# Placement of the per-expert gate/scale copy (`keep_gate`) in the Scalar engine's MoE unit sequence

A Trainium2 kernel in raw Bass, reviewed for correctness before it was run.

## The reference

~~~python
import jax, jax.numpy as jnp
from jax import lax
import numpy as np
D_MODEL = 1024
BATCH = 1
SEQ = 256
DEPTH = 2
N_MIXERS = 2
MIX_WIDTH = D_MODEL
MEM_TOKENS = 256
MEM_HEADS = 4
MEM_WIDTH = MIX_WIDTH // 4
MEM_HEAD_DIM = MEM_WIDTH // MEM_HEADS
MAIN_WIDTH = MIX_WIDTH - MEM_WIDTH
ML_HEADS = 4
ML_HEAD_DIM = MAIN_WIDTH // ML_HEADS
ML_CHUNK = 64
CONV_WIDTH = 4
MLA_HEADS = 6
MLA_NOPE = 128
MLA_ROPE = 64
MLA_QK = MLA_NOPE + MLA_ROPE
MLA_V = MAIN_WIDTH // MLA_HEADS
Q_LORA = 384
KV_LORA = 128
ROPE_THETA = 10000.0
Q_BLOCK = 128
D_FF = 3584
N_EXPERTS = 8
TOP_K = 2
EPS = 1e-6
ML_IN = 4 * MAIN_WIDTH + 2 * ML_HEADS + MEM_WIDTH
MLA_IN = Q_LORA + KV_LORA + MLA_ROPE + MEM_WIDTH
kernel_name = "hybrid_mlstm_mla_memory_moe"
def split_cols(t, sizes):
    idx = np.cumsum(sizes)[:-1].tolist()
    return jnp.split(t, idx, axis=-1)
def rms_norm(x, g):
    xf = x.astype(jnp.float32)
    y = xf * lax.rsqrt(jnp.mean(xf * xf, axis=-1, keepdims=True) + EPS)
    return (y * g.astype(jnp.float32)).astype(x.dtype)
def swiglu(x, w_gate, w_up, w_down):
    return (jax.nn.silu(x @ w_gate) * (x @ w_up)) @ w_down
def causal_depthwise_conv(u, w):
    C = u.shape[-1]
    return lax.conv_general_dilated(
        u, w[:, None, :].astype(u.dtype), window_strides=(1,),
        padding=[(w.shape[0] - 1, 0)], dimension_numbers=('NWC', 'WIO', 'NWC'),
        feature_group_count=C)
def rope_tail(t, positions):
    half = MLA_ROPE // 2
    inv_freq = ROPE_THETA ** (-jnp.arange(half, dtype=jnp.float32) / half)
    ang = positions.astype(jnp.float32)[..., None] * inv_freq
    cos = jnp.cos(ang)[:, :, None, :]
    sin = jnp.sin(ang)[:, :, None, :]
    t_pass, t_rot = t[..., :-MLA_ROPE], t[..., -MLA_ROPE:]
    x1 = t_rot[..., :half].astype(jnp.float32)
    x2 = t_rot[..., half:].astype(jnp.float32)
    rot = jnp.concatenate([x1 * cos - x2 * sin, x2 * cos + x1 * sin], axis=-1).astype(t.dtype)
    return jnp.concatenate([t_pass, rot], axis=-1)
def memory_attention(mq, mem_k, mem_v, q_gain, k_gain):
    B, S, _ = mq.shape
    q = rms_norm(mq.reshape(B, S, MEM_HEADS, MEM_HEAD_DIM), q_gain)
    k = rms_norm(mem_k, k_gain)
    s = jnp.einsum('bshd,bmhd->bhsm', q, k).astype(jnp.float32) * MEM_HEAD_DIM ** -0.5
    p = jax.nn.softmax(s, axis=-1).astype(mem_v.dtype)
    return jnp.einsum('bhsm,bmhd->bshd', p, mem_v).reshape(B, S, MEM_WIDTH)
def mlstm_chunkwise(q, k, v, i_pre, log_f):
    B, S, H, Dh = q.shape
    L = ML_CHUNK
    NC = S // L
    f32 = jnp.float32
    def chunks(t):
        t = t.astype(f32).reshape((B, NC, L, H) + t.shape[3:])
        return jnp.moveaxis(t, (1, 3), (0, 2))
    xs = (chunks(q), chunks(k) * Dh ** -0.5, chunks(v), chunks(i_pre), chunks(log_f))
    causal = jnp.tril(jnp.ones((L, L), dtype=bool))
    def step(carry, inp):
        C, n, m = carry
        qc, kc, vc, ig, lf = inp
        b = jnp.cumsum(lf, axis=-1)
        log_d = jnp.where(causal, b[..., :, None] - b[..., None, :] + ig[..., None, :], -jnp.inf)
        inter = b + m[..., None]
        m_row = jnp.maximum(inter, jnp.max(log_d, axis=-1))
        d = jnp.exp(log_d - m_row[..., None])
        s_inter = jnp.exp(inter - m_row)
        qk = jnp.einsum('bhld,bhsd->bhls', qc, kc) * d
        num = jnp.einsum('bhls,bhsd->bhld', qk, vc) + s_inter[..., None] * jnp.einsum('bhvk,bhlk->bhlv', C, qc)
        den = jnp.sum(qk, axis=-1) + s_inter * jnp.einsum('bhk,bhlk->bhl', n, qc)
        h = num / jnp.maximum(jnp.abs(den), jnp.exp(-m_row))[..., None]
        b_last = b[..., -1]
        g = b_last[..., None] - b + ig
        m_new = jnp.maximum(b_last + m, jnp.max(g, axis=-1))
        w = jnp.exp(g - m_new[..., None])
        decay = jnp.exp(b_last + m - m_new)
        C_new = decay[..., None, None] * C + jnp.einsum('bhs,bhsv,bhsk->bhvk', w, vc, kc)
        n_new = decay[..., None] * n + jnp.einsum('bhs,bhsk->bhk', w, kc)
        return (C_new, n_new, m_new), h
    init = (jnp.zeros((B, H, Dh, Dh), f32), jnp.zeros((B, H, Dh), f32), jnp.zeros((B, H), f32))
    _, hs = lax.scan(step, init, xs)
    return jnp.moveaxis(hs, (0, 2), (1, 3)).reshape(B, S, H, Dh).astype(q.dtype)
def causal_block_attention(q, k, v):
    B, S, H, Dq = q.shape
    qh = q.transpose(0, 2, 1, 3)
    kh = k.transpose(0, 2, 1, 3)
    vh = v.transpose(0, 2, 1, 3)
    kpos = jnp.arange(S)
    scale = Dq ** -0.5
    def block(i):
        start = i * Q_BLOCK
        qb = lax.dynamic_slice_in_dim(qh, start, Q_BLOCK, axis=2)
        s = jnp.einsum('bhqd,bhkd->bhqk', qb, kh).astype(jnp.float32) * scale
        qpos = start + jnp.arange(Q_BLOCK)
        s = jnp.where(kpos[None, :] <= qpos[:, None], s, -jnp.inf)
        p = jax.nn.softmax(s, axis=-1).astype(vh.dtype)
        return jnp.einsum('bhqk,bhkd->bqhd', p, vh)
    out = lax.map(block, jnp.arange(S // Q_BLOCK))
    return jnp.moveaxis(out, 0, 1).reshape(B, S, H, v.shape[-1])
def mlstm_layer(xn, mem_k, mem_v, w_in, conv_w, b_i, b_f, h_norm, mq_norm, mk_norm, w_out):
    B, S, _ = xn.shape
    qk, v, o, ig, fg, mq = split_cols(xn @ w_in, [2 * MAIN_WIDTH, MAIN_WIDTH, MAIN_WIDTH, ML_HEADS, ML_HEADS, MEM_WIDTH])
    qk = jax.nn.silu(causal_depthwise_conv(qk, conv_w))
    q, k = jnp.split(qk, 2, axis=-1)
    heads = lambda t: t.reshape(B, S, ML_HEADS, ML_HEAD_DIM)
    i_pre = (ig + b_i).astype(jnp.float32)
    log_f = jax.nn.log_sigmoid((fg + b_f).astype(jnp.float32))
    h_tilde = mlstm_chunkwise(heads(q), heads(k), heads(v), i_pre, log_f)
    h = rms_norm(h_tilde, h_norm) * jax.nn.sigmoid(heads(o))
    y_mem = memory_attention(mq, mem_k, mem_v, mq_norm, mk_norm)
    return jnp.concatenate([h.reshape(B, S, MAIN_WIDTH), y_mem], axis=-1) @ w_out
def mla_layer(xn, positions, mem_k, mem_v, w_in, cq_norm, ckv_norm, w_uq, w_ukv, q_norm, k_norm, mq_norm, mk_norm, w_out):
    B, S, _ = xn.shape
    c_q, c_kv, k_r, mq = split_cols(xn @ w_in, [Q_LORA, KV_LORA, MLA_ROPE, MEM_WIDTH])
    q = (rms_norm(c_q, cq_norm) @ w_uq).reshape(B, S, MLA_HEADS, MLA_QK)
    kv = (rms_norm(c_kv, ckv_norm) @ w_ukv).reshape(B, S, MLA_HEADS, MLA_NOPE + MLA_V)
    k_nope, v = jnp.split(kv, [MLA_NOPE], axis=-1)
    k = jnp.concatenate([k_nope, jnp.broadcast_to(k_r[:, :, None, :], (B, S, MLA_HEADS, MLA_ROPE))], axis=-1)
    q = rope_tail(rms_norm(q, q_norm), positions)
    k = rope_tail(rms_norm(k, k_norm), positions)
    o = causal_block_attention(q, k, v)
    y_mem = memory_attention(mq, mem_k, mem_v, mq_norm, mk_norm)
    return jnp.concatenate([o.reshape(B, S, MAIN_WIDTH), y_mem], axis=-1) @ w_out
def moe_swiglu(xn, w_router, we_gate, we_up, we_down):
    logits = (xn @ w_router).astype(jnp.float32)
    top_v, top_i = lax.top_k(logits, TOP_K)
    top_w = jax.nn.softmax(top_v, axis=-1)
    gates = jnp.sum(jax.nn.one_hot(top_i, N_EXPERTS, dtype=jnp.float32) * top_w[..., None], axis=-2)
    y = jnp.zeros_like(xn)
    for e in range(N_EXPERTS):
        y = y + gates[..., e:e + 1].astype(xn.dtype) * swiglu(xn, we_gate[e], we_up[e], we_down[e])
    return y
def setup_inputs(seed: int = 0) -> dict:
    key = jax.random.key(seed)
    ks = iter(jax.random.split(key, 48))
    f32 = jnp.float32
    nrm = lambda shape, fan_in: jax.random.normal(next(ks), shape, f32) * fan_in ** -0.5
    gain = lambda n: 1.0 + 0.02 * jax.random.normal(next(ks), (n,), f32)
    x = jax.random.normal(next(ks), (BATCH, SEQ, D_MODEL), f32)
    mem = jax.random.normal(next(ks), (BATCH, MEM_TOKENS, D_MODEL), f32)
    offset = jax.random.randint(next(ks), (BATCH, 1), 0, 1024, dtype=jnp.int32)
    positions = offset + jnp.arange(SEQ, dtype=jnp.int32)[None, :]
    return {
        "x": x, "mem": mem, "positions": positions,
        "mem_norm": gain(D_MODEL), "w_mem_kv": nrm((D_MODEL, 2 * MEM_WIDTH), D_MODEL),
        "ln_mix0": gain(D_MODEL), "w_in0": nrm((D_MODEL, ML_IN), D_MODEL),
        "conv_w0": nrm((CONV_WIDTH, 2 * MAIN_WIDTH), CONV_WIDTH),
        "b_i0": 0.1 * jax.random.normal(next(ks), (ML_HEADS,), f32),
        "b_f0": 3.0 + 0.1 * jax.random.normal(next(ks), (ML_HEADS,), f32),
        "h_norm0": gain(ML_HEAD_DIM), "mq_norm0": gain(MEM_HEAD_DIM), "mk_norm0": gain(MEM_HEAD_DIM),
        "w_out0": nrm((MIX_WIDTH, D_MODEL), MIX_WIDTH),
        "ln_ffn0": gain(D_MODEL), "w_gate0": nrm((D_MODEL, D_FF), D_MODEL),
        "w_up0": nrm((D_MODEL, D_FF), D_MODEL), "w_down0": nrm((D_FF, D_MODEL), D_FF),
        "ln_mix1": gain(D_MODEL), "w_in1": nrm((D_MODEL, MLA_IN), D_MODEL),
        "cq_norm1": gain(Q_LORA), "ckv_norm1": gain(KV_LORA),
        "w_uq1": nrm((Q_LORA, MLA_HEADS * MLA_QK), Q_LORA),
        "w_ukv1": nrm((KV_LORA, MLA_HEADS * (MLA_NOPE + MLA_V)), KV_LORA),
        "q_norm1": gain(MLA_QK), "k_norm1": gain(MLA_QK),
        "mq_norm1": gain(MEM_HEAD_DIM), "mk_norm1": gain(MEM_HEAD_DIM),
        "w_out1": nrm((MIX_WIDTH, D_MODEL), MIX_WIDTH),
        "ln_ffn1": gain(D_MODEL), "w_router1": nrm((D_MODEL, N_EXPERTS), D_MODEL),
        "we_gate1": nrm((N_EXPERTS, D_MODEL, D_FF), D_MODEL),
        "we_up1": nrm((N_EXPERTS, D_MODEL, D_FF), D_MODEL),
        "we_down1": nrm((N_EXPERTS, D_FF, D_MODEL), D_FF),
    }
def reference(x, mem, positions, mem_norm, w_mem_kv,
              ln_mix0, w_in0, conv_w0, b_i0, b_f0, h_norm0, mq_norm0, mk_norm0, w_out0,
              ln_ffn0, w_gate0, w_up0, w_down0,
              ln_mix1, w_in1, cq_norm1, ckv_norm1, w_uq1, w_ukv1, q_norm1, k_norm1, mq_norm1, mk_norm1, w_out1,
              ln_ffn1, w_router1, we_gate1, we_up1, we_down1):
    B, M, _ = mem.shape
    mem_k, mem_v = jnp.split(rms_norm(mem, mem_norm) @ w_mem_kv, 2, axis=-1)
    mem_k = mem_k.reshape(B, M, MEM_HEADS, MEM_HEAD_DIM)
    mem_v = mem_v.reshape(B, M, MEM_HEADS, MEM_HEAD_DIM)
    h = x
    for layer in range(DEPTH):
        if layer % N_MIXERS == 0:
            h = h + mlstm_layer(rms_norm(h, ln_mix0), mem_k, mem_v, w_in0, conv_w0, b_i0, b_f0,
                                h_norm0, mq_norm0, mk_norm0, w_out0)
        else:
            h = h + mla_layer(rms_norm(h, ln_mix1), positions, mem_k, mem_v, w_in1, cq_norm1, ckv_norm1,
                              w_uq1, w_ukv1, q_norm1, k_norm1, mq_norm1, mk_norm1, w_out1)
        if layer % 2 == 0:
            h = h + swiglu(rms_norm(h, ln_ffn0), w_gate0, w_up0, w_down0)
        else:
            h = h + moe_swiglu(rms_norm(h, ln_ffn1), w_router1, we_gate1, we_up1, we_down1)
    return h
_drawn_inputs = setup_inputs
def setup_inputs(seed=0):
    import zlib
    import numpy as np
    out = dict(_drawn_inputs(seed))
    spreads = {}
    factors = {'mem_norm': 3.296,
     'b_i0': 64.0,
     'mq_norm0': 8.0,
     'mk_norm0': 4.388,
     'ln_mix1': 3.004,
     'cq_norm1': 4.691,
     'ckv_norm1': 3.122,
     'q_norm1': 2.763,
     'k_norm1': 4.873,
     'mq_norm1': 8.0,
     'mk_norm1': 8.0,
     'ln_ffn1': 4.959}
    for name, (base, spread) in spreads.items():
        noise = np.random.default_rng([zlib.crc32(name.encode()), seed]).standard_normal(out[name].shape)
        drawn = base * np.exp(spread * noise) if base else spread * noise
        out[name] = __import__('jax').numpy.asarray(drawn.astype(out[name].dtype))
    for name, factor in factors.items():
        out[name] = (out[name] * factor).astype(out[name].dtype)
    return out
~~~

## The kernel before

This version deadlocked:

~~~text
DeadlockException: Deadlock detected!
simulate(): machine quiescent with 24 timeline(s) still parked — deadlock:
  core 0 I-3423: parked on DeviceAcquire { device: Engine { engine: PE, component: WAIT_STAGE }, role: OTHER, parts: DeviceParts { mask: 65535, mode: 0 } }
  core 0 I-3423: parked on SemWait { wait: SyncWait { sync_type: semaphore, id: 107, ant_name: Some("lo_ready"), wait_mode: sem_ge_reg, wait_value: None, wait_reg: Some("PE_tmp_3420") }, receive_overhead_ns: 29 }
  core 0 I-3424: parked on DeviceAcquire { device: Engine { engine: PE, component: WAIT_STAGE }, role: OTHER, parts: DeviceParts { mask: 65535, mode: 0 } }
  core 0 I-3425: parked on DeviceAcquire { device: Engine { engine: PE, component: WAIT_STAGE }, role: OTHER, parts: DeviceParts { mask: 65535, mode: 0 } }
  core 0 I-3426: parked on DeviceAcquire { device: Engine { engine: PE, component: WAIT_STAGE }, role: OTHER, parts: DeviceParts { mask: 65535, mode: 0 } }
  core 0 I-3427: parked on DeviceAcquire { device: Engine { engine: PE, component: WAIT_STAGE }, role: OTHER, parts: DeviceParts { mask: 65535, mode: 0 } }
  core 0 I-3428: parked on DeviceAcquire { device: Engine { engine: PE, component: WAIT_STAGE }, role: OTHER, parts: DeviceParts { mask: 65535, mode: 0 } }
  core 0 I-3430: parked on DeviceAcquire { device: Engine { engine: PE, component: WAIT_STAGE }, role: OTHER, parts: DeviceParts { mask: 65535, mode: 0 } }
[cut]
~~~

Parts that the change does not touch are left out, as marked.

~~~python
from contextlib import ExitStack
import concourse.bass as bass
from concourse import mybir
F32 = mybir.dt.float32
F32R = mybir.dt.float32r
I32 = mybir.dt.int32
ALU = mybir.AluOpType
ACT = mybir.ActivationFunctionType
AX = mybir.AxisListType.X
P = 128
EPS = 1e-6
ROPE_THETA = 10000.0
NEG = -1e30
TWO_PI = (201 / 32, 2029 / 2**20, 3.0199159819e-07)
INV_2PI = 0.15915494309189535
HALF_PI = 1.5707963267948966
PI_BOUND = 3.1415925
MAGIC = 1.5 * 2**23
RSQRT_BITS = float(0x5F3759DF)
RAW_SLOTS = 6
SPLIT_SLOTS = 6
CHUNK = 2048
PIECE = CHUNK // 2
# ... lines 24 to 31 left out
):
    _, S, D = x.shape
    TB = S // P
    KD = D // P
    MH = 4
    MEMW = w_mem_kv.shape[1] // 2
    MD = MEMW // MH
    MAIN = D - MEMW
    LH = b_i0.shape[0]
    LD = MAIN // LH
    QKB = 2 * MAIN // P
    QB = 384 // P
    TAPS = conv_w0.shape[0]
    NOPE = 128
    ROPE = MD
    HALF = ROPE // 2
    QKD = q_norm1.shape[0]
    AH = w_uq1.shape[1] // QKD
    VD = MAIN // AH
    QL = w_uq1.shape[0]
    NE = w_router1.shape[1]
    FF = w_gate0.shape[1]
    FC = 512
    NF = FF // FC
    FB = FC // P
    NU_MAX = 3
    UNITS = NE + NU_MAX
    assert (S, D, MD, LD, AH, QL) == (256, 1024, 64, 192, 6, 384) and FF % FC == 0
    with ExitStack() as ctx:
        sem_of = {}
        def sem(name):
            if name not in sem_of:
                sem_of[name] = ctx.enter_context(nc.semaphore(name))
            return sem_of[name]
        def sb(name, shape, dt=F32, scope=ctx):
            return scope.enter_context(nc.sbuf_tensor(name, shape, dt))
        B = [ctx.enter_context(nc.psum_tensor(f"bank{i}", [P, 512], F32)) for i in range(8)]
# ... lines 69 to 108 left out
        G_QN, G_KN, G_MQ, G_MK = at, at + 1, (at + 2, at + 3), (at + 4, at + 5)
        G = {name: a for name, (a, _) in rows.items()}
# ... lines 111 to 168 left out
        x_rows = nc.dram_tensor("x_rows", [S + P, D], F32, kind="Internal").ap()
        h_rows = nc.dram_tensor("h_rows", [S + P, D], F32, kind="Internal").ap()
# ... lines 171 to 186 left out
        C_MEM = k_halves(w_mem_kv, 0, 2 * MEMW)[0]
        C_GM = k_halves(w_in0, 4 * MAIN, 2 * LH + MEMW)[0]
        C_QK = len(chunks)
        for t in range(8):
            k_halves(w_in0, t * 384, 384)
        C_V = C_QK + 8
# ... lines 193 to 195 left out
        C_FFN = len(chunks)
        FFN_CHUNKS = 6 * NF
# ... lines 198 to 202 left out
        C_UQ = C_IN1 + len(chunks)
        for t in range(3):
            add_chunk((QL // P, 384), w_uq1.rearrange("(k p) n -> p k n", p=P)[:, :, 384 * t:384 * t + 384])
        C_UKV = C_IN1 + len(chunks)
# ... lines 207 to 211 left out
        C_MOE = C_IN1 + len(chunks)
        sizes = {i: s for i, (s, _) in enumerate(first)} | {C_IN1 + i: s for i, (s, _) in enumerate(chunks)}
        straight = {i: v for i, (_, v) in enumerate(first)} | {C_IN1 + i: v for i, (_, v) in enumerate(chunks)}
        UP, DOWN = (KD // 2, FC), (2, D)
# ... lines 216 to 226 left out
        TERMS = ((0, 0), (0, 1), (1, 0))
# ... lines 228 to 230 left out
        F = lambda ap: ap.bitcast(F32)
        raw_here = [sem(f"raw_here{i}") for i in range(RAW_SLOTS)]
        hi_ready, lo_ready, piece_used = sem("hi_ready"), sem("lo_ready"), sem("piece_used")
        N_ROW_DMAS = len(rows) + 2 + 4 + 1
# ... lines 235 to 884 left out
        def _(act):
# ... lines 886 to 1023 left out
            gates_out(0)
            splits_to(2 * C_OUT0 + 1)
            act.wait_ge(sem("mnum_psum"), LH)
            for hd in range(LH):
                for t in range(TB):
                    c = t * LH + hd
                    ins = act.activation(flat3(decay[:, :, :])[:, c * LD:(c + 1) * LD], B[hd][:, t * S:t * S + LD],
                                         ACT.Square, accum_out=stat[:, 0, c:c + 1])
                ins.then_inc(sem("head_sumsq"), 1)
            splits_to(2 * C_OUT0 + 3)
            gates_out(1)
            high_T(KD, 8, None)
            splits_to(2 * C_OUT0 + 7)
            act.wait_ge(sem("angles_ready"), 1)
            act.activation(sin[:, :, :], angle[:, 2, :, :], ACT.Sin).then_inc(sem("rope_ready"), 1)
            act.activation(cos[:, :, :], angle[:, 3, :, :], ACT.Sin).then_inc(sem("rope_ready"), 1)
            splits_to(2 * C_FFN + 3)
            norm_rows(("tile_evacuated", (copied(TILE_OUT0),) * TB))
            high_T(KD, 12, G["ffn0"])
            def silu_gate(c, more, n):
                act.wait_ge(piece_used, 2 * (c + more))
                if not isinstance(n, int) or n > 0:
                    act.wait_ge(sem("act_done"), n)
                for b in range(2):
                    ins = act.activation(silu_g[:, b * 512:(b + 1) * 512], B[b][:, :], ACT.Silu)
                ins.then_inc(sem("silu_done"), 1)
            def high_act(c, more, n):
                act.wait_ge(sem("act_done"), n + 1)
                act.wait_ge(piece_used, 2 * (c + more))
                act.activation(aT_hi[:, :, :].rearrange("p q s -> p (q s)"), act_f[:, :], ACT.Copy).then_inc(
                    sem("aT_hi_ready"), 1)
            def ffn_body(i, next_shape):
                c, more = C_FFN + 4, 6 * i
                def pieces(a, b):
                    for j in range(a, b):
                        split_high(2 * c + j, DOWN if 8 <= j < 12 else UP if j < 8 else next_shape, more, i)
                pieces(4, 6)
                high_act(c, more, i)
                pieces(6, 9)
                silu_gate(c + 2, more, i + 1)
                pieces(9, 16)
            p0 = 2 * C_FFN
            for j in (4, 5):
                split_high(p0 + j, UP)
            silu_gate(C_FFN + 2, 0, 0)
            for j in range(6, 12):
                split_high(p0 + j, UP)
            with act.Fori(0, NF - 2) as i:
                ffn_body(i, UP)
            ffn_body(NF - 2, DOWN)
            act.wait_ge(piece_used, 2 * (C_FFN + 40))
            for b in range(2):
                act.wait_ge(sem("act_done" if b else "act_half"), NF if b else 1)
                act.activation(aT_hi[:, 2 * b:2 * b + 2, :].rearrange("p q s -> p (q s)"), act_f[:, b * 512:(b + 1) * 512],
                               ACT.Copy).then_inc(sem("aT_hi_half"), 1)
            done[0] = 2 * C_IN1
            splits_to(2 * C_IN1 + 1)
            norm_rows(("half_added", (1, 2)))
            high_T(KD, 16, G["mix1"])
            splits_to(2 * C_IN1 + 7)
            act.wait_ge(piece_used, 2 * (C_IN1 + 2))
            act.wait_ge(sem("mix1_scale"), 1)
            for tb in range(TB):
                ins = act.activation(c1[:, tb, :], tile_bank(TILE_IN1, tb)[:, :], ACT.Copy,
                                     scale=stat[:, 4, 36 + tb:37 + tb])
            ins.then_inc(sem("tile_evacuated"), 1)
            act.wait_ge(sem("tile_evacuated"), copied(TILE_IN1))
            for n, cols in enumerate((slice(0, QL), slice(QL, QL + P))):
                for tb in range(TB):
                    act.activation(scr[:, 2 * n + tb, 0:cols.stop - cols.start], c1[:, tb, cols],
                                   ACT.Square, accum_out=stat[:, 0, 24 + 2 * n + tb:25 + 2 * n + tb]).then_inc(
                        sem("lora_sumsq"), 1)
            splits_to(2 * C_UQ + 1)
            high_T(4, 20, G["cq"])
            splits_to(2 * C_UQ + 3)
            act.wait_ge(piece_used, 2 * (C_IN1 + 4))
            for tb in range(TB):
                ins = act.activation(c2[:, tb, :], tile_bank(TILE_IN1 + 1, tb)[:, 0:320], ACT.Copy,
                                     scale=stat[:, 4, 36 + tb:37 + tb])
            ins.then_inc(sem("tile_evacuated"), 1)
            splits_to(2 * C_UQ + 5)
            act.wait_ge(sem("lora_sumsq"), 4)
            H12 = TB * AH
            def uq_out(t):
                whole(C_UQ + t + 1)
                act.wait_ge(sem("lora_scale"), 1)
                for tb in range(TB):
                    ins = act.activation(qS[:, tb, 2 * t:2 * t + 2, :].rearrange("p h d -> p (h d)"),
                                         tile_bank(TILE_IN1 + 2 + t, tb)[:, 0:384], ACT.Copy,
                                         scale=stat[:, 4, 24 + tb:25 + tb])
                ins.then_inc(sem("tile_evacuated"), 1)
                act.wait_ge(sem("tile_evacuated"), copied(TILE_IN1 + 2 + t))
                for tb in range(TB):
                    for hd in (2 * t, 2 * t + 1):
                        c = tb * AH + hd
                        act.activation(scr[:, hd, tb * QKD:(tb + 1) * QKD], qS[:, tb, hd, :], ACT.Square,
                                       accum_out=stat[:, 0, c:c + 1]).then_inc(sem("qk_sumsq"), 1)
            def ukv_out(t):
                whole(C_UKV + t + 1)
                for tb in range(TB):
                    src = tile_bank(TILE_IN1 + 5 + t, tb)[:, :].rearrange("p (h d) -> p h d", h=2)
                    act.activation(kS[:, tb, 2 * t:2 * t + 2, :], src[:, :, 0:NOPE], ACT.Copy,
                                   scale=stat[:, 4, 26 + tb:27 + tb])
                    ins = act.activation(vS[:, tb, 2 * t:2 * t + 2, :], src[:, :, NOPE:], ACT.Copy,
                                         scale=stat[:, 4, 26 + tb:27 + tb])
                ins.then_inc(sem("tile_evacuated"), 1)
                act.wait_ge(sem("tile_evacuated"), copied(TILE_IN1 + 5 + t))
                for tb in range(TB):
                    for hd in (2 * t, 2 * t + 1):
                        c = H12 + tb * AH + hd
                        act.activation(kT[:, hd, tb * P:(tb + 1) * P], kS[:, tb, hd, :], ACT.Square,
                                       accum_out=stat[:, 0, c:c + 1]).then_inc(sem("qk_sumsq"), 1)
            for t in range(3):
                uq_out(t)
                splits_to(2 * (C_UKV + t) + 1)
            for t in range(3):
                ukv_out(t)
            def turned(dst, src, n, **kw):
                act.wait_ge(sem("headsT_psum"), n)
                act.activation(dst, src, ACT.Copy, **kw).then_inc(sem("headsT_ready"), 1)
            two = lambda ap: ap.rearrange("p h s -> p (h s)")
            for b in range(3):
                turned(two(qT[:, 2 * b:2 * b + 2, :]), B[4 + b][:, :], b + 1, scale=small[:, 60:61])
            turned(two(qrT[:, 0:2, :]), B[7][:, :], 4)
            turned(qrT[:, 2, :], B[4][:, 0:S], 5)
            mem_exps(1)
            act.wait_ge(sem("qk_sumsq"), 2 * H12)
            for b in range(3):
                turned(two(kT[:, 2 * b:2 * b + 2, :]), B[5 + b][:, :], 6 + b)
            turned(two(krT[:, 0:2, :]), B[4][:, :], 9)
            turned(krT[:, 2, :], B[5][:, 0:S], 10)
            mem_turned(1, pmT_1)
            splits_to(2 * C_OUT1 + 1)
            def probs_turned(hd):
                act.wait_ge(sem("pT_psum"), hd + 1)
                act.activation(pT[:, hd, :], B[4 + hd % 4][:, 0:384], ACT.Copy).then_inc(sem("pT_ready"), 1)
            def probs_exp(hd):
                act.wait_ge(sem("score_bias"), hd + 1)
                for t in range(TB):
                    c = t * AH + hd
                    part_s = scr[:, hd, 0:P] if t == 0 else scr[:, hd, P:P + S]
                    ins = act.activation(part_s, part_s, ACT.Exp, bias=small[:, 12 + c:13 + c], scale=small[:, c:c + 1],
                                         accum_out=small[:, 24 + c:25 + c])
                ins.then_inc(sem("probs_exp"), 1)
            probs_exp(0)
            probs_exp(1)
            probs_exp(2)
            probs_turned(0)
            splits_to(2 * C_OUT1 + 2)
            probs_exp(3)
            high_T(2, 22, None, bank0=3, k0=6)
            probs_turned(1)
            splits_to(2 * C_OUT1 + 3)
            probs_exp(4)
            probs_turned(2)
            high_T(2, 23, None, bank0=2)
            probs_exp(5)
            probs_turned(3)
            probs_turned(4)
            high_T(2, 24, None, bank0=3, k0=2)
            splits_to(2 * C_OUT1 + 5)
            probs_turned(5)
            high_T(2, 25, None, bank0=0, k0=4)
            splits_to(2 * (C_MOE + 1) + 1)
            act.wait_ge(sem("tile_evacuated"), copied(TILE_OUT1))
            for t in range(TB):
                sumsq(h[:, t, 0:512], 2 * t, xr[:, t, 0:512]).then_inc(sem("sumsq_ready"), 1)
            for t in range(TB):
                act.wait_ge(sem("router_psum"), 2 * t + 1)
                act.activation((act_f, silu_g)[t][:, 0:512], B[2 * t][:, :], ACT.Copy).then_inc(sem("router_first"), 1)
            for t in range(TB):
                act.wait_ge(sem("rows_added"), 2 * TB + t + 1)
                sumsq(h[:, t, 512:1024], 2 * t + 1, xr[:, t, 512:1024]).then_inc(sem("sumsq_ready"), 1)
            act.wait_ge(sem("sumsq_ready"), 8 * TB)
            for t in range(TB):
                act.activation(xr[:, t, :], h[:, t, :], ACT.Copy).then_inc(sem("rows_kept"), 1)
            def gathered(u):
                for b in range(2):
                    act.wait_ge(sem("gather_psum"), 2 * u + b + 1)
                    for kk in range(4):
                        k = 4 * b + kk
                        ins = act.activation(xT_hi[:, k, 0:P], B[b][:, kk * P:(kk + 1) * P], ACT.Copy,
                                             scale=gains[:, G["ffn1"] + k:G["ffn1"] + k + 1])
                    ins.then_inc(sem("gather_hi"), 1)
            def e_silu(c, more, n):
                act.wait_ge(piece_used, 2 * (c + more))
                if n is not None:
                    act.wait_ge(sem("eact_done"), n)
                act.activation(silu_g[:, 0:FC], B[0][:, :], ACT.Silu, scale=gslot[:, 1:2]).then_inc(sem("esilu_done"), 1)
            def e_high(n):
                act.wait_ge(sem("eaT_psum"), n + 1)
                act.activation(aT_hi[:, :, 0:P], B[2][:, :].rearrange("p (q s) -> p q s", q=FB), ACT.Copy).then_inc(
                    sem("eaT_hi"), 1)
            def keep_gate(u):
                act.wait_ge(sem("slots_known"), u + 1)
                act.activation(gslot[:, :], slot[:, 0:2], ACT.Copy).then_inc(sem("turned"), 1)
            def unit(u, last=False):
                more, lap, n0, p0 = FFN_CHUNKS * u, NF * u, NF * u, 2 * C_MOE
                for j in (4, 5):
                    split_high(p0 + j, UP, more, lap)
                e_silu(C_MOE + 2, more, None)
                for j in (6, 7):
                    split_high(p0 + j, UP, more, lap)
                for j in range(8, 12):
                    split_high(p0 + j, UP, more, lap)
                def e_step(i, next_shape):
                    c, m, lp = C_MOE + 4, more + 6 * i, lap + i
                    def pieces(a, b):
                        for j in range(a, b):
                            split_high(2 * c + j, DOWN if 8 <= j < 12 else UP if j < 8 else next_shape, m, lp)
                    pieces(4, 9)
                    e_high(n0 + i)
                    e_silu(c + 2, m, n0 + i + 1)
                    pieces(9, 16)
                with act.Fori(0, NF - 2) as i:
                    e_step(i, UP)
                e_step(NF - 2, DOWN)
                e_high(n0 + NF - 1)
                if not last:
                    for j in (0, 1):
                        split_high(p0 + 2 * FFN_CHUNKS + j, UP, more, lap)
                    gathered(u + 1)
                    for j in (2, 3):
                        split_high(p0 + 2 * FFN_CHUNKS + j, UP, more, lap)
                if last:
                    act.wait_ge(sem("rows_turned"), u - (NE - 1) + 1)
                    act.activation(onehotT[:, :], B[3][:, 0:S], ACT.Copy).then_inc(sem("onehotT_ready"), 1)
                act.wait_ge(piece_used, 2 * (C_MOE + FFN_CHUNKS + more))
                if not last:
                    act.wait_ge(sem("scattered"), 16 * u + 32)
                for half in range(2):
                    act.activation((ys_hi if last else y_out)[:, half * 512:(half + 1) * 512], B[4 + half][:, :], ACT.Copy,
                                   scale=gslot[:, 0:1]).then_inc(sem("ys_hi" if last else "y_scaled"), 1)
                if not last:
                    act.wait_ge(sem("y_scaled"), 2 * u + 2)
                    keep_gate(u + 1)
            gathered(0)
            act.wait_ge(sem("top_diff"), 1)
            act.activation(rt[:, 8, :, 0:1], rt[:, 7, :, 0:1], ACT.Exp).then_inc(sem("top_exp"), 1)
            act.activation(small[:, 63:64], iota[:, 0:1], ACT.Silu)
            keep_gate(0)
            with act.Fori(0, NE - 1) as u:
                unit(u)
            unit(NE - 1, last=True)
            act.wait_ge(sem("units_known"), 1)
            for j in range(NU_MAX):
                n_over = act.value_load(unit_i[0:1, 3:4], min_val=0, max_val=NU_MAX)
                with act.If(n_over > j):
                    for i in range(4):
                        split_high(2 * C_MOE + i, UP, FFN_CHUNKS * (NE + j), NF * (NE + j))
                    gathered(NE + j)
                    act.wait_ge(sem("ys_hi"), 2 * j + 2)
                    keep_gate(NE + j)
                    unit(NE + j, last=True)
        @block.vector
        def _(dve):
            steps = [0]
            def step(ins):
                steps[0] += 1
                ins.then_inc(sem("dve_step"), 1)
            def settle():
                dve.wait_ge(sem("dve_step"), steps[0])
            def chain(ins):
                step(ins)
                settle()
            done = [0]
            def split_low(p, shape, more=0):
                c, half = p // 2, p % 2
                dve.wait_ge(hi_ready, p + 1 + 2 * more)
                dve.tensor_tensor(split_piece(w_lo, c, shape, half), raw_piece(c, shape, half),
                                  F(split_piece(w_hi, c, shape, half)), ALU.subtract).then_inc(lo_ready, 1)
            def splits_to(p):
                while done[0] <= p:
                    split_low(done[0], shape_of(done[0] // 2))
                    done[0] += 1
            def variance(n, width, c0=0):
                chain(dve.tensor_scalar(stat[:, 1, c0:c0 + n], stat[:, 0, c0:c0 + n], 1.0 / width, EPS, ALU.mult, ALU.add))
            def rsqrt(n, c0=0):
                v, t, r = stat[:, 1, c0:c0 + n], stat[:, 2, c0:c0 + n], stat[:, 4, c0:c0 + n]
                chain(dve.tensor_scalar(t.bitcast(I32), v.bitcast(I32), 1, None, ALU.logical_shift_right))
                chain(dve.tensor_scalar(r.bitcast(I32), t.bitcast(I32), -1.0, RSQRT_BITS, ALU.mult, ALU.add))
                for i in range(3):
                    chain(dve.tensor_tensor(t, r, r, ALU.mult))
                    chain(dve.scalar_tensor_tensor(out=t, in0=t, scalar=0.25 ** i, in1=v, op0=ALU.mult, op1=ALU.mult))
                    chain(dve.scalar_tensor_tensor(out=r, in0=t, scalar=-3.0, in1=r, op0=ALU.add, op1=ALU.mult))
                chain(dve.tensor_scalar(r, r, -0.125, None, ALU.mult))
            sums = [2 * TB]
            def norm_rows():
                sums[0] += 2 * TB
                dve.wait_ge(sem("sumsq_ready"), sums[0])
                chain(dve.tensor_reduce(stat[:, 3, 0:TB], stat[:, 0, 0:2 * TB].rearrange("p (t a) -> p t a", t=TB), AX, ALU.add))
                chain(dve.tensor_scalar(stat[:, 1, 0:TB], stat[:, 3, 0:TB], 1.0 / D, EPS, ALU.mult, ALU.add))
                rsqrt(TB)
                for t in range(TB):
                    dve.tensor_scalar(xr[:, t, :], h[:, t, :], stat[:, 4, t:t + 1], None, ALU.mult).then_inc(
                        sem("rows_normed"), 1)
            def low_T(nk, base, gain, bank0=0, k0=0):
                for b in range(nk // 2):
                    dve.wait_ge(sem("xT_hi_ready"), base + b + 1)
                    for kk in range(2):
                        k = 2 * b + kk
                        ins = dve.scalar_tensor_tensor(
                            out=xT_lo[:, k0 + k, :], in0=B[bank0 + b][:, kk * S:(kk + 1) * S],
                            scalar=1.0 if gain is None else gains[:, gain + k:gain + k + 1],
                            in1=F(xT_hi[:, k0 + k, :]), op0=ALU.mult, op1=ALU.subtract)
                    ins.then_inc(sem("xT_ready"), 1)
            for n in range(2):
                dve.wait_ge(sem("sumsq_ready"), TB * (n + 1))
                variance(TB, D, n * TB)
                rsqrt(TB, n * TB)
                for t in range(TB):
                    src, dst = (mem_rows[t], mem_rows[t]) if n == 0 else (h[:, t, :], xr[:, t, :])
                    dve.tensor_scalar(dst, src, stat[:, 4, n * TB + t:n * TB + t + 1], None, ALU.mult).then_inc(
                        sem("rows_normed"), 1)
            dve.wait_ge(sem("gains_ready"), 2)
            low_T(KD, 0, G["mem"])
            splits_to(2 * C_GM + 1)
            low_T(KD, 4, G["mix0"], bank0=4)
            splits_to(2 * C_GM + 3)
            for t in range(TB):
                dve.wait_ge(sem("vm_copied"), t + 1)
                ins = dve.tensor_copy(km[:, t, :], B[t][:, 0:MEMW])
            ins.then_inc(sem("mem_copied"), 1)
            splits_to(2 * C_QK + 1)
            dve.wait_ge(sem("mem_copied"), 1)
            def head_sums(src, dst, scratch):
                chain(dve.tensor_tensor(scratch, src, src, ALU.mult))
                chain(dve.tensor_reduce(dst, scratch, AX, ALU.add))
            kmv = km[:, :, :].rearrange("p t (h d) -> p (t h) d", h=MH)
            head_sums(kmv, stat[:, 0, 0:TB * MH], og[:, 0, 0:TB * MEMW].rearrange("p (n d) -> p n d", n=TB * MH))
            dve.wait_ge(sem("tile_evacuated"), 1)
            head_sums(gm[:, :, 2 * LH:].rearrange("p t (h d) -> p t h d", h=MH),
                      stat[:, 0, 8:16].rearrange("p (t h) -> p t h", t=TB),
                      og[:, 1, 0:TB * MEMW].rearrange("p (t h d) -> p t h d", t=TB, h=MH))
            variance(16, MD)
            rsqrt(16)
            step(dve.tensor_copy(msmall[:, 0, :], stat[:, 4, 8:16]))
            dve.tensor_tensor(kmv, kmv, stat[:, 4, 0:TB * MH].unsqueeze(2).to_broadcast([P, TB * MH, MD]),
                              ALU.mult).then_inc(sem("km_normed"), 1)
            splits_to(2 * C_QK + 3)
            dve.wait_ge(sem("bias_here"), 16 * 3)
            dve.wait_ge(sem("gates_psum"), 1)
            step(dve.tensor_scalar(gr[:, 0, :], B[6][0:LH, 0:S], gate_bias[:, 0:1], None, ALU.add))
            chain(dve.tensor_scalar(gr[:, 2, :], B[6][0:LH, S:2 * S], gate_bias[:, 1:2], None, ALU.add))
            dve.scalar_tensor_tensor(out=gr[:, 1, :], in0=gr[:, 2, :], scalar=-1.0, in1=gr[:, 2, :], op0=ALU.mult,
                                     op1=ALU.max).then_inc(sem("gate_abs"), 1)
            step(dve.tensor_scalar(gr[:, 2, :], gr[:, 2, :], 0.0, None, ALU.min))
            dve.wait_ge(sem("qmT_psum"), 1)
            step(dve.tensor_copy(qmT[:, :, :].rearrange("p a s -> p (a s)"), B[7][:, :]))
            splits_to(2 * C_QK + 7)
            dve.wait_ge(sem("gate_ln"), 1)
            settle()
            chain(dve.tensor_tensor(gr[:, 2, :], gr[:, 2, :], gr[:, 1, :], ALU.subtract))
            dve.wait_ge(sem("consts_ready"), 1)
            chain(dve.memset(gr[:, 7, :], 1.0))
            chain(dve.tensor_tensor_scan(gr[:, 6, :], gr[:, 7, :], gr[:, 2, :], 0.0, ALU.mult, ALU.add))
            chain(dve.tensor_tensor(gr[:, 3, :], gr[:, 0, :], gr[:, 6, :], ALU.subtract))
            chain(dve.tensor_tensor_scan(gr[:, 4, :], gr[:, 7, :], gr[:, 3, :], 0.0, ALU.mult, ALU.max))
            dve.tensor_tensor(gr[:, 5, :], gr[:, 6, :], gr[:, 4, :], ALU.add).then_inc(sem("gate_m"), 1)
            def conv(t):
                dve.wait_ge(sem("qk_copied"), t + 1)
                for tap in range(TAPS - 2, -1, -1):
                    if tap < TAPS - 2:
                        settle()
                    for q in range(QB):
                        b = QB * t + q
                        ins = dve.scalar_tensor_tensor(
                            out=qkT[:, b, :], in0=qk_in[:, t % 2, q, tap:tap + S],
                            scalar=convw[:, tap * QKB + b:tap * QKB + b + 1], in1=qkT[:, b, :],
                            op0=ALU.mult, op1=ALU.add)
                        if tap == 0 and q == QB - 1:
                            ins.then_inc(sem("conv_done"), 1)
                        else:
                            step(ins)
            conv(0)
            splits_to(2 * C_QK + 11)
            dve.wait_ge(sem("gate_cols_psum"), 1)
            chain(dve.tensor_copy(small[:, 0:2 * TB * LH], B[5][:, 0:2 * TB * LH]))
            conv(1)
            splits_to(2 * C_QK + 13)
            dve.wait_ge(sem("peak_psum"), 1)
            for hd in range(LH):
                peak = B[6 + hd // 2][:, (hd % 2) * S:(hd % 2 + 1) * S]
                step(dve.tensor_scalar(decay[:, hd, 0:S], peak, small[:, hd:hd + 1], 0.0, ALU.subtract, ALU.max))
                dve.tensor_scalar(decay[:, hd, S:S + P], peak[:, P:S], small[:, LH + hd:LH + hd + 1], 0.0, ALU.subtract,
                                  ALU.max).then_inc(sem("decay_exp"), 1)
            splits_to(2 * C_QK + 15)
            conv(2)
            splits_to(2 * C_V + 3)
            chain(dve.tensor_tensor(small[:, 40:41], gains[:, G_MQ[0]:G_MQ[0] + 1], gains[:, G_MK[0]:G_MK[0] + 1], ALU.mult))
            dve.wait_ge(sem("kmT_ready"), 1)
            dve.tensor_scalar(kmTs_0, kmT[:, :, :], small[:, 40:41], float(MD) ** -0.5, ALU.mult, ALU.mult).then_inc(
                sem("mem_ops_ready"), 1)
            for hd in range(LH):
                dve.wait_ge(sem("decay_ready"), hd + 1)
                diag = decay[:, hd, :].rearrange("p (b c) -> p b c", b=3)[:, 0:3:2, :]
                step(dve.tensor_tensor(diag, diag, upto[:, :, :], ALU.mult))
            conv(3)
            def mem_max(layer):
                for hd in range(MH):
                    dve.wait_ge(sem("mem_scores"), MH * layer + hd + 1)
                    step(dve.tensor_reduce(msmall[:, 3, hd:hd + MH + 1:MH],
                                           B[hd][:, :].rearrange("p (t s) -> p t s", t=TB), AX, ALU.max))
                settle()
                dve.scalar_tensor_tensor(out=msmall[:, 1, :], in0=msmall[:, 3, :], scalar=-1.0, in1=msmall[:, 0, :],
                                         op0=ALU.mult, op1=ALU.mult).then_inc(sem("mem_bias"), 1)
            def mem_out(layer):
                dve.wait_ge(sem("mem_probs"), MH * (layer + 1))
                chain(dve.reciprocal(msmall[:, 3, :], msmall[:, 2, :]))
                dve.wait_ge(sem("mem_out_psum"), layer + 1)
                dve.tensor_tensor(
                    y[:, :, MAIN:].rearrange("p t (h d) -> p t h d", h=MH),
                    B[0][:, :].rearrange("p (t h d) -> p t h d", t=TB, h=MH),
                    msmall[:, 3, :].rearrange("p (t h) -> p t h", t=TB).unsqueeze(3).to_broadcast([P, TB, MH, MD]),
                    ALU.mult).then_inc(sem("mem_added"), 1)
            mem_max(0)
            splits_to(2 * C_V + 9)
            splits_to(2 * C_V + 11)
            mem_out(0)
            splits_to(2 * C_V + 13)
            for hd in range(LH):
                dve.wait_ge(sem("mscores_psum"), hd + 1)
                if hd == 0:
                    settle()
                dve.scalar_tensor_tensor(out=decay[:, hd, :], in0=B[hd][:, 0:384], scalar=float(LD) ** -0.5,
                                         in1=decay[:, hd, :], op0=ALU.mult, op1=ALU.mult).then_inc(
                    sem("mweights_ready"), 1)
            splits_to(2 * C_V + 15)
            ogv = og[:, :, :].rearrange("p t (h d) -> p t h d", h=LH)
            def gate_gain(t):
                dve.wait_ge(sem("tile_evacuated"), 4 + t)
                for tb in range(TB):
                    step(dve.tensor_tensor(ogv[:, tb, 2 * t:2 * t + 2, :], ogv[:, tb, 2 * t:2 * t + 2, :],
                                           hnorm_bc[:, :].unsqueeze(1).to_broadcast([P, 2, LD]), ALU.mult))
            gate_gain(0)
            splits_to(2 * C_OUT0 + 1)
            rec = small[:, 16:24].rearrange("p (t h) -> p t h", t=TB)
            for hd in range(LH):
                dve.wait_ge(sem("head_sumsq"), hd + 1)
                den = B[hd][:, LD:LD + S + 1:S]
                step(dve.tensor_scalar(small[:, 24 + hd:24 + hd + LH + 1:LH], den, -1.0, None, ALU.mult))
                settle()
                step(dve.tensor_tensor(rec[:, :, hd], small[:, 24 + hd:24 + hd + LH + 1:LH], den, ALU.max))
            settle()
            chain(dve.tensor_tensor(small[:, 16:24], small[:, 16:24], small[:, 8:16], ALU.max))
            chain(dve.reciprocal(small[:, 16:24], small[:, 16:24]))
            chain(dve.tensor_tensor(stat[:, 0, 0:8], stat[:, 0, 0:8], small[:, 16:24], ALU.mult))
            chain(dve.tensor_tensor(stat[:, 0, 0:8], stat[:, 0, 0:8], small[:, 16:24], ALU.mult))
            variance(8, LD)
            rsqrt(8)
            chain(dve.tensor_tensor(small[:, 24:32], small[:, 16:24], stat[:, 4, 0:8], ALU.mult))
            def heads_out(pair):
                for hd in (2 * pair, 2 * pair + 1):
# ... lines 1477 to 1904 left out
_INS = [
# ... lines 1906 to 1911 left out
def kernel(**inputs):
# ... lines 1913 to 1918 left out
    for name in _INS:
        a = _np.ascontiguousarray(inputs[name])
        arrays[f"in_{name}_dram"] = a
        args.append(nc.dram_tensor(f"in_{name}_dram", a.shape, _mybir.dt.from_np(a.dtype), kind="ExternalInput").ap())
    shape = tuple(inputs["x"].shape)
    args.append(nc.dram_tensor("out_0_dram", shape, _mybir.dt.float32, kind="ExternalOutput").ap())
# ... lines 1925 to 1928 left out
~~~

## The change

The Scalar engine should no longer wait for a unit's slot values before it has split the first up-projection pieces, because the other engines need those pieces to progress. `keep_gate(u)` therefore moves from the tail of the previous unit, the loop prologue and the overflow branch into `unit(u)` itself. It now runs after `split_high` of pieces 4 and 5 and before the first `e_silu`, the first reader of `gslot`. One call per unit remains, so the `slots_known` and `turned` counts stay the same.

~~~diff
--- before.py
+++ after.py
@@ -1220,8 +1220,9 @@
             def unit(u, last=False):
                 more, lap, n0, p0 = FFN_CHUNKS * u, NF * u, NF * u, 2 * C_MOE
                 for j in (4, 5):
                     split_high(p0 + j, UP, more, lap)
+                keep_gate(u)
                 e_silu(C_MOE + 2, more, None)
                 for j in (6, 7):
                     split_high(p0 + j, UP, more, lap)
                 for j in range(8, 12):
@@ -1255,14 +1256,12 @@
                     act.activation((ys_hi if last else y_out)[:, half * 512:(half + 1) * 512], B[4 + half][:, :], ACT.Copy,
                                    scale=gslot[:, 0:1]).then_inc(sem("ys_hi" if last else "y_scaled"), 1)
                 if not last:
                     act.wait_ge(sem("y_scaled"), 2 * u + 2)
-                    keep_gate(u + 1)
             gathered(0)
             act.wait_ge(sem("top_diff"), 1)
             act.activation(rt[:, 8, :, 0:1], rt[:, 7, :, 0:1], ACT.Exp).then_inc(sem("top_exp"), 1)
             act.activation(small[:, 63:64], iota[:, 0:1], ACT.Silu)
-            keep_gate(0)
             with act.Fori(0, NE - 1) as u:
                 unit(u)
             unit(NE - 1, last=True)
             act.wait_ge(sem("units_known"), 1)
@@ -1272,9 +1271,8 @@
                     for i in range(4):
                         split_high(2 * C_MOE + i, UP, FFN_CHUNKS * (NE + j), NF * (NE + j))
                     gathered(NE + j)
                     act.wait_ge(sem("ys_hi"), 2 * j + 2)
-                    keep_gate(NE + j)
                     unit(NE + j, last=True)
         @block.vector
         def _(dve):
             steps = [0]
~~~

## The check

The check is the build for the chip, then a run in the instruction-level simulator with its race detector on. The run must end, and the outputs must be finite and agree with the reference within bounds. The ways it can end:

A. it passes
B. a data race: two accesses to the same memory (SBUF, PSUM or DRAM) that nothing orders, a PSUM bank conflict among them
C. a semaphore race: a wait that different increments can meet, or an increment or clear that is not ordered with a wait and can change what the wait sees
D. deadlock or hang: instructions wait on each other for ever, whether the build finds the cycle, the simulator stops, or the run times out
E. NaN or inf turns up in an output or on the way
F. wrong values: finite, but they differ from the reference by more than the check allows
G. a read of memory that was never written or still holds another tile's data, or an access out of bounds
H. the build refuses the kernel: no space, an operand or instruction that the hardware rules do not allow, or a check of the builder such as low-precision accumulation
I. the chip stops the program with an error

## The review, before the run

**Deadlock.** Before the change, the Scalar engine ran `keep_gate`, which waits on `slots_known`, ahead of `split_high` for pieces 4 and 5. PE is reported parked on `lo_ready` with a register value. `lo_ready` needs DVE's `split_low`, which needs `hi_ready` from `split_high`. If DVE reaches the slot work only after `split_low` of 4 and 5, the old order is a cycle and the new order cuts it.

Pieces 4 and 5 do not appear to need anything from the new unit. The previous unit already waited for `piece_used` at `2 * (C_MOE + FFN_CHUNKS + more)`, so its split buffers are free. If the slot work sat behind pieces 6 and 7, the cycle would remain, because those come after `keep_gate` and `e_silu`. The DVE and PE unit code is not shown, so this is plausible but not proved.

**Counts.**
- Before: `keep_gate(0)`, then `keep_gate(u + 1)` for u = 0..6, then `NE + j` in the overflow branch.
- After: `keep_gate(u)` for u = 0..6 in the loop, 7 in the peeled unit, then `NE + j`.
- The thresholds `u + 1` run 1..8 and then `NE + j + 1`, and `turned` gets one increment per unit. Nothing is doubled or lost.

**`gslot`, write after read.** The last readers on the Scalar engine in a unit are the two output activations with `scale=gslot[:, 0:1]`. `act.wait_ge(sem("y_scaled"), 2 * u + 2)` remains at the end of a looped unit. The overflow branch keeps `act.wait_ge(sem("ys_hi"), 2 * j + 2)`. Both precede the next `keep_gate`. Safe for these readers.

**`slot`.** `keep_gate` waits on `slots_known` before reading. The copy still increments `turned`, which a producer can use before overwriting. The release is later than before, but the first two splits do not depend on it. Probably safe.

**`gslot`, read after write.** This place deserves the least trust. The new sequence is `keep_gate(u)` and then at once `e_silu(C_MOE + 2, more, None)`. The first writes `gslot[:, :]`. The second reads `scale=gslot[:, 1:2]` on the same engine.

With `n=None`, the only wait between them is `piece_used >= 2 * (C_MOE + 2 + more)`, meaning pieces 0..3 of this unit are consumed. The Scalar engine split those four pieces earlier: for unit 0 in `splits_to(2 * (C_MOE + 1) + 1)`, later in the previous unit's tail or the overflow branch. PE can therefore raise that count with no knowledge of the copy. If the deadlock is as read above, PE had passed those pieces while `keep_gate` was still waiting. The copy's own increment goes to `turned`, and no shown line on the Scalar engine waits for it.

Program order on one engine is not enough. The Trainium skill's VectorE page reports a ScalarE accumulator output read stale when the next op uses it as its `scale`. The kernel follows that rule elsewhere. `c1` is written, `tile_evacuated` incremented and awaited, and only then is `c1` read. `xr` is rewritten only after `sumsq_ready`, and `gslot` itself only after `y_scaled` or, in the overflow branch, `ys_hi`.

The old placement had two large splits between the copy and its reader; now they are adjacent. Ordering would need a hidden waiter on `turned` that feeds pieces 0..3, which looks unlikely. Later `e_silu` calls wait for `eact_done`, which descends from the first `esilu_done`, so only the first call per unit is exposed.

**Other state.** `silu_g` reuse, the `aT_hi`, `y_out` and `scattered` protocol, PSUM banks, shapes and dtypes are unchanged. The Silu table preload still precedes the loop. The copied values are the same, so a simulator that executes in order would show no numerical difference. The `gslot[:, 1:2]` scale is a legal [P, 1] operand.

Chances: A 33%, B 43%, C 2%, D 17%, E 1%, F 2%, G 1%, H 1%, I 0%.

Forecast: B

## The result

The version failed with a data race.

~~~text
RaceCondition: Single-core race (core 0)
READ(gslot) without proper synchronization with prior op WRITE(gslot) which is Activation instruction #430, but this READ is only synchronized with Activation instructions through #428.
Prior Instruction I-5954 : ACT Activation wait:S[slots_known]>=R[Activation_tmp_5951] out=[dt.float32@gslot_set:[[2, 128], [1, 2]]] in=[dt.float32@slot_set:[[3, 128], [1, 2]], 0, 1, 0] func=ActivationFunctionType.Copy  update:S[turned]++1
Current Instruction I-5960 : ACT Activation wait:S[piece_used]>=R[Activation_tmp_5957] out=[dt.float32@silu_g_set:[[1024, 128], [1, 512]]] in=[dt.float32@bank0_set:[[512, 128], [1, 512]], 0, dt.float32@gslot_set+1:[[2, 128], [1, 1]], 0] func=ActivationFunctionType.Silu  update:S[esilu_done]++1
~~~

## The repair

A later version passed the same check. Against the failing version:

~~~diff
--- before.py
+++ after.py
@@ -1216,18 +1216,19 @@
                     sem("eaT_hi"), 1)
             def keep_gate(u):
                 act.wait_ge(sem("slots_known"), u + 1)
                 act.activation(gslot[:, :], slot[:, 0:2], ACT.Copy).then_inc(sem("turned"), 1)
             def unit(u, last=False):
                 more, lap, n0, p0 = FFN_CHUNKS * u, NF * u, NF * u, 2 * C_MOE
                 for j in (4, 5):
                     split_high(p0 + j, UP, more, lap)
                 keep_gate(u)
+                act.wait_ge(sem("turned"), u + 1)
                 e_silu(C_MOE + 2, more, None)
                 for j in (6, 7):
                     split_high(p0 + j, UP, more, lap)
                 for j in range(8, 12):
                     split_high(p0 + j, UP, more, lap)
                 def e_step(i, next_shape):
                     c, m, lp = C_MOE + 4, more + 6 * i, lap + i
                     def pieces(a, b):
                         for j in range(a, b):
~~~

## Why

The race lies between two neighbouring steps on the Scalar engine. In `unit`, `keep_gate(u)` is now followed at once by `e_silu(C_MOE + 2, more, None)`.

- **The write.** `keep_gate` issues `act.activation(gslot[:, :], slot[:, 0:2], ACT.Copy).then_inc(sem("turned"), 1)`. This is the tool's I-5954: it waits on `slots_known`, writes both columns of `gslot`, and updates `turned`.
- **The read.** `e_silu` issues a Silu with `scale=gslot[:, 1:2]`. This is I-5960: its input list holds `gslot_set+1`, its wait is on `piece_used`, and its update goes to `esilu_done`.

Nothing shown between the two waits for the copy to complete. With `n=None` the branch `act.wait_ge(sem("eact_done"), n)` is skipped. The one wait left is `act.wait_ge(piece_used, 2 * (c + more))` with `c = C_MOE + 2`. It says that weight pieces before this unit's piece 4 have been consumed. The Scalar engine splits pieces 0 to 3 ahead of `keep_gate(u)`: in an earlier `splits_to`, in the previous unit's tail, or in the overflow branch. Their consumption therefore proves nothing about the copy.

The checker says the same in numbers. The write is Activation instruction #430, and the read is ordered only through #428. Issue order on one engine does not count as ordering here.

The repair adds one line between the two calls, `act.wait_ge(sem("turned"), u + 1)`. Each shown `keep_gate` adds one to `turned`, once per unit:

- `keep_gate(0)` takes it to 1.
- The looped units u = 0..6 take it to 7, and the peeled unit 7 takes it to 8.
- Overflow unit `NE + j` takes it to `NE + j + 1`, since overflow units run for consecutive j.

So the threshold `u + 1` is met by this unit's own copy and not by an earlier one. The increment is attached to the copy itself, so it marks completion. That is a cure, not a way round the checker. It also covers the unit's later readers of `gslot` on the Scalar engine, the Silus inside `e_step` and the output activations with `scale=gslot[:, 0:1]`, because they are issued behind the same wait.

The repair contains nothing else. The placement of `keep_gate` after the splits of pieces 4 and 5 stays. The version before the move deadlocked, and the version with the move and the added wait passes. A wait added behind an engine's own increment cannot release a deadlock, so the move removed it.

The old code placed the wait on `slots_known` ahead of a unit's `split_high` of pieces 4 and 5 (before the loop, at a looped unit's tail, or in the overflow branch), and PE was found parked on `lo_ready`. The Vector and PE code of the unit is left out, so the rest of that cycle is not settled.

Three further points are open. The old order also had no shown wait on `turned`; its run deadlocked, so whether it would have raced as well was not run. The trip of the reported pair is not given. The identity of #428 is also unsettled, because the body of `split_high` is left out.

## On a chip

It would probably do harm: the Silu could take the previous unit's scale, or in the first unit whatever `gslot` held, and give wrong expert rows without an error. This rests on the Trainium skill's VectorE page, which reports a ScalarE accumulator output read stale when the next op uses it as its `scale`. That case is close but not identical, since here the value is an ordinary activation output and the wait on `piece_used` may or may not delay the reader long enough.

## The review in hindsight

The review forecast the right letter and named the exact pair. The deciding step was to list what orders the copy before its reader, and to find that "The copy's own increment goes to `turned`, and no shown line on the Scalar engine waits for it."

It then worked out what the remaining `piece_used` wait really proves: pieces 0 to 3, all split before the copy. That closed off the tempting view that any wait in between is enough. The comparison with `c1`, where `tile_evacuated` is incremented and then awaited on the same engine before the read, showed that the kernel itself treats program order as insufficient.

Its expectation that the move would break the deadlock also held up: the moved call stays in the version that passes. The cycle it proposed through the Vector engine was not confirmed. Its reservation about this pair, that a hidden waiter on `turned` might feed pieces 0 to 3, was fair with so much code left out, and the tool message settled it.

## What to carry to other kernels

When a small producer is moved next to its consumer on the same engine, list the waits between the two and ask of each whether the increments that satisfy it depend on the producer. A wait whose increments do not depend on the producer does not order them, and for compute instructions off TensorE neither does issue order on one engine. If the producing instruction itself already increments a semaphore, consider a wait by its own engine for the count that this increment reaches, and check that no other increment can meet that count. A change that breaks a deadlock by reordering needs this check for every value the moved step writes.
